# A change to a kernel

A Trainium2 kernel in Tile. Each change is traced through the code before it is run; then its result is given, and at the end why.

## The inputs

From the reference program:

~~~python
D_MODEL = 1024
BATCH = 1
SEQ = 512
DEPTH = 2
CHUNK = 64
Q_BLOCK = 128
N_MIXERS = 2
SB_HEADS = 16
SB_HEAD_DIM = D_MODEL // SB_HEADS
DIFF_HEADS = 8
DIFF_HEAD_DIM = D_MODEL // (2 * DIFF_HEADS)
DIFF_V_DIM = 2 * DIFF_HEAD_DIM
ROPE_THETA = 500000.0
ROT_DIM = DIFF_HEAD_DIM // 4
D_FF = -(-8 * D_MODEL // (3 * 256)) * 256
EPS = 1e-6
NEG_INF = -1e30
N_SB = (DEPTH + 1) // 2
N_DIFF = DEPTH // 2
DEPTH_2 = 1
NORM_EPS = 1e-6
POOL_WINDOWS = (2, 4, 8, 16)
POOL_GROUPS = 4
POOL_WIDTH = D_MODEL // 2
POOL_GROUP_DIM = POOL_WIDTH // POOL_GROUPS
ATTN_HEADS = 8
ATTN_HEAD_DIM = 64
ATTN_WIDTH = ATTN_HEADS * ATTN_HEAD_DIM
SSD_HEAD_DIM = 64
SSD_WIDTH = D_MODEL
SSD_HEADS = SSD_WIDTH // SSD_HEAD_DIM
SSD_GROUPS = 2
SSD_STATE = 128
SSD_CONV = 4
SSD_CHUNK = 128
SSD_CONV_CH = SSD_WIDTH + 2 * SSD_GROUPS * SSD_STATE
N_BRANCH = 3
FFN_DIM = 2816
FFN_CONV = 3
IN_TOTAL = sum(IN_SPLITS)
_drawn_inputs = setup_inputs
def setup_inputs(seed=0):
    out = dict(first_inputs(seed))
    for name, value in second_inputs(seed + 1).items():
        if name != "x":
            out[name + "_2"] = value
    return out
def setup_inputs(seed=0):
    import zlib
    import numpy as np
    out = dict(_drawn_inputs(seed))
    spreads = {}
    factors = {'q_norm': 4.804,
     'k_norm': 4.826,
     'lambda_k1': 175.104,
     'lambda_q2': 6.997,
     'lambda_k2': 8.0,
     'sub_norm': 4.884,
     'norm_mix_2': 4.574,
     'ssd_conv_b_2': 6.147,
     'ssd_norm_2': 23.5,
     'norm_ffn_2': 6.045,
     'ffn_conv_b_2': 6.19,
     'norm_final_2': 25.535,
     'lambda_q1': 64.0,
     'ssd_d_2': 64.0,
     'pool_scale_2': 2.715}
    for name, (base, spread) in spreads.items():
        noise = np.random.default_rng([zlib.crc32(name.encode()), seed]).standard_normal(out[name].shape)
        drawn = base * np.exp(spread * noise) if base else spread * noise
        out[name] = jnp.asarray(drawn.astype(out[name].dtype))
    for name, factor in factors.items():
        out[name] = (out[name] * factor).astype(out[name].dtype)
    return out
~~~

## The kernel

This version passes the check below. Parts that the changes do not touch are left out, as marked.

~~~python
import math
from contextlib import ExitStack
import numpy as np
import concourse.bass as bass
import concourse.tile as tile
from concourse import mybir
F32 = mybir.dt.float32
F32R = mybir.dt.float32r
BF16 = mybir.dt.bfloat16
I32 = mybir.dt.int32
AF = mybir.ActivationFunctionType
ALU = mybir.AluOpType
AX = mybir.AxisListType
PSUM = bass.MemoryType.PSUM
P = 128
S = 512
D = 1024
NK = D // P
NT = S // P
FF = 2816
NF = FF // P
HF = NF // 2
EPS = 1e-6
# ... lines 24 to 30 stand in the diff
    row, col = i[:, None], i[None, :]
    c[:, C_ID:C_ID + P] = np.eye(P)
    c[:, C_TRI:C_TRI + P] = row <= col
    for h in range(24):
        for part in range(3):
            c[32 * part + h, C_SEL + h] = 1.0
    for g in range(4):
        w = 2 << g
        c[:, C_CNT + 16 * g:C_CNT + 16 * g + 16] = 1.0 / np.minimum(np.arange(16) + 1, w)
    c[:, C_INVF:C_INVF + 8] = np.array(
        [1.0, 0.1939227432012558, 0.03760603070259094, 0.007292664609849453, 0.0014142135623842478,
# ... lines 42 to 55 stand in the diff
    a = _off
    _off += n
    return a
V_AN0, V_FN0, V_AN1, V_FN1 = _cols(8), _cols(8), _cols(8), _cols(8)
V_NM, V_NF, V_NL = _cols(8), _cols(8), _cols(8)
V_PS, V_CW, V_CB, V_SN, V_SD = _cols(4), _cols(48), _cols(12), _cols(8), _cols(8)
# ... lines 62 to 66 left out
def vec_table(a):
    v = np.zeros((P, V_W), np.float32)
    def put(c, x):
        x = np.asarray(x).reshape(-1, P)
# ... lines 71 to 77 left out
    put(V_CB, a["ssd_conv_b_2"][0]); put(V_SN, a["ssd_norm_2"][0])
    put(V_SD, np.repeat(a["ssd_d_2"][0], 64))
# ... lines 80 to 83 left out
    for c, n in ((V_GQ, "q_norm"), (V_GK, "k_norm")):
        g = np.array(a[n][0])
        g[:16] = 1.0
        put(c, np.concatenate([g, g]))
    for i, n in enumerate(("lambda_q1", "lambda_q2", "lambda_k1", "lambda_k2")):
# ... lines 89 to 97 left out
def pack(w):
    K, N = w.shape
    return np.ascontiguousarray(
        w.reshape(K // P, P, N // P, P).transpose(2, 1, 0, 3)).reshape(N // P, P, K)
def packm(w):
    K, N = w.shape
    return np.ascontiguousarray(
        w.reshape(2, 4, P, N // 256, 256).transpose(3, 0, 2, 1, 4)).reshape(N // 256 * 2, P, 1024)
def packd(w):
    return np.ascontiguousarray(
        w.reshape(2, HF, P, NK, P).transpose(0, 3, 2, 1, 4)).reshape(2 * NK, P, HF * P)
def ilv(a, b):
    return np.ascontiguousarray(np.stack([a, b], 1)).reshape(-1, *a.shape[1:])
def layout(a):
    o = {}
    o["xT"] = np.ascontiguousarray(a["x"][0].T)
    o["pos"] = np.ascontiguousarray(a["positions"][0].reshape(NT, P).T)
    o["cst"] = const_table()
    o["msk"] = mask_table()
# ... lines 117 to 125 left out
    c = np.cumsum([0, 512, 512, 512, 512, 8, 1024, 1536, 16, 3072])
# ... lines 127 to 130 left out
    fd = np.zeros((D, P), np.float32)
# ... lines 132 to 137 left out
    o["b_pm"] = np.ascontiguousarray(a["pool_mix_2"][0].transpose(1, 0, 2)).reshape(P, 512)
# ... lines 139 to 146 left out
L1_ORDER = "p0 s0 s1 m0 p1 s2 m1 s3 o0 m2 p2 s4 o1 m3 s5 o2 m4 p3 s6 o3 m5 s7 o4 m6 o5 m7 o6 o7"
class Net:
    def __init__(self, ctx, tc, d, out):
        self.tc, self.nc, self.d, self.out = tc, tc.nc, d, out
        self.n = 0
        self.tabs, self.lam = None, None
        e = ctx.enter_context
        self.cp = e(tc.tile_pool(name="cp", bufs=1))
        self.wp = e(tc.tile_pool(name="wp", bufs=3))
        self.hp = e(tc.tile_pool(name="hp", bufs=1))
        self.tp = e(tc.tile_pool(name="tp", bufs=2))
        self.pp = e(tc.tile_pool(name="pp", bufs=1, space=PSUM))
    def nm(self, s):
        self.n += 1
        return f"{s}_{self.n}"
    def tl(self, pool, shape, dt, tag, bufs):
        return pool.tile(shape, dt, tag=tag, bufs=bufs, name=self.nm(tag))
    def ps(self, tag="mm"):
        return self.pp.tile([P, 512], F32, tag=tag, bufs={"mm": 2, "a": 2, "b": 2, "c": 1, "o": 1}[tag], name=self.nm(tag))
    def tmp(self, tag="tmp", bufs=4, shape=(P, 512), dt=F32):
        return self.tl(self.tp, list(shape), dt, tag, bufs)
    def v(self, c):
        return self.vec[:, c:c + 1]
    def split(self, hi, lo, src, gain=None):
        nc = self.nc
        if gain is None:
            nc.scalar.copy(hi, src)
            nc.vector.tensor_tensor(lo, src, hi.bitcast(F32), ALU.subtract)
        else:
            nc.scalar.activation(hi, src, AF.Copy, scale=gain)
            nc.vector.scalar_tensor_tensor(lo, src, gain, hi.bitcast(F32), ALU.mult, ALU.subtract)
    def fetch_w(self, ap, F):
        raw = self.wp.tile([P, F], F32, tag="raw", bufs=3, name=self.nm("raw"))
        self.nc.sync.dma_start(raw, ap)
        return raw
    def load_w(self, ap, F):
        raw = self.early.pop(0) if self.early else self.fetch_w(ap, F)
        hi = self.wp.tile([P, F], F32R, tag="whi", bufs=3, name=self.nm("whi"))
        lo = self.wp.tile([P, F], F32R, tag="wlo", bufs=3, name=self.nm("wlo"))
        self.split(hi, lo, raw)
        return hi, lo
    def mm3(self, ps, w, rhs, ks, first=True, last=True):
        hi, lo = w
        for n, (j, k) in enumerate(ks):
            rh, rl = rhs(k)
            c = slice(j * P, j * P + P)
            f, z = first and n == 0, last and n == len(ks) - 1
            self.nc.tensor.matmul(ps, hi[:, c], rh, start=f, stop=False)
            self.nc.tensor.matmul(ps, hi[:, c], rl, start=False, stop=False)
            self.nc.tensor.matmul(ps, lo[:, c], rh, start=False, stop=z)
    def h(self, k):
        return self.hh[k], self.hl[k]
    def proj(self, ap, rhs=None, nk=NK, tag="mm"):
        ps = self.ps(tag)
        w = self.load_w(ap, nk * P)
        self.mm3(ps, w, rhs or self.h, [(j, j) for j in range(nk)])
# ... lines 203 to 210 left out
    def proj_tok(self, ap, c, evac, tag="mm"):
        w = [self.load_w(ap[2 * c + i], 1024) for i in range(2)]
        for tp in range(2):
            ps = self.ps(tag)
            for t in (2 * tp, 2 * tp + 1):
                o = ps[:, (t % 2) * 256:(t % 2) * 256 + 256]
                tk = slice(t * P, t * P + P)
                for k in range(NK):
                    hi, lo = w[k // 4]
                    wc = slice((k % 4) * 256, (k % 4) * 256 + 256)
                    hh, hl = self.hh[k][:, tk], self.hl[k][:, tk]
                    self.nc.tensor.matmul(o, hh, hi[:, wc], start=t % 2 == 0 and k == 0, stop=False)
                    self.nc.tensor.matmul(o, hh, lo[:, wc], start=False, stop=False)
# ... lines 224 to 226 left out
    def rsqrt(self, out, m, t, ln=False):
        nc = self.nc
        if ln:
            nc.scalar.activation(t, m, AF.Ln)
            nc.scalar.activation(out, t, AF.Exp, scale=-0.5)
# ... lines 232 to 235 left out
        nc.vector.tensor_scalar(t, t, -0.5, 1.5, ALU.mult, ALU.add)
        nc.vector.tensor_tensor(out, out, t, ALU.mult)
    def setup(self, early):
# ... lines 239 to 243 left out
        for k in range(NK):
            t = self.tl(self.hp, [P, S], F32, "x", NK)
            nc.sync.dma_start(t, self.d["xT"][k * P:(k + 1) * P, :])
            self.x.append(t)
            if k in (1, 4) and early:
                self.early.append(self.fetch_w(self.d[early][len(self.early)], 1024))
# ... lines 250 to 257 stand in the diff
        warm = self.tmp("sq", 2, (P, 512), BF16)
        nc.gpsimd.memset(warm, 0.0)
        ps = self.ps("o")
        for i in range(12):
            nc.tensor.matmul(ps, warm[:, :P], warm, start=i == 0, stop=i == 11)
    def norm(self, g, tok=False, first=False, ln=False):
        nc = self.nc
        self.hh, self.hl = [], []
        acc = self.tmp("acc", 1)
        def square(k):
            if k == 0:
                nc.scalar.activation(acc, self.x[0], AF.Square)
            else:
                sq = self.tmp("sq", 2)
                nc.scalar.activation(sq, self.x[k], AF.Square)
                (nc.vector if first else nc.gpsimd).tensor_tensor(acc, acc, sq, ALU.add)
        for k in range(NK):
            hh = self.tl(self.hp, [P, S], F32R, "hh", NK)
            hl = self.tl(self.hp, [P, S], F32R, "hl", NK)
            self.split(hh, hl, self.x[k], self.v(g + k))
            self.hh.append(hh)
            self.hl.append(hl)
            if not first:
                square(k)
        if first:
# ... lines 283 to 290 left out
    def rms_tok(self, accs, ln=False):
        nc = self.nc
        ps = self.ps("o")
        todo = [(c, a) for a in accs for c in range(NT)]
        for n, (c, a) in enumerate(todo):
# ... lines 296 to 298 left out
        nc.vector.tensor_scalar(m, ps.rearrange("p (c k) -> p c k", k=P)[:, :, 0], 1.0 / D, EPS, ALU.mult, ALU.add)
# ... lines 300 to 302 left out
        for c in range(NT):
            k = slice(c * P, c * P + P)
# ... lines 305 to 309 left out
    def rms_row(self, acc, n):
        nc = self.nc
        ps = self.ps("o")
        nc.tensor.matmul(ps, self.ones, acc, start=True, stop=True)
        m, t, r = self.tmp("sq", 2), self.tmp("sq", 2), self.tmp("rB", 2)
        nc.vector.tensor_scalar(m, ps, 1.0 / n, EPS, ALU.mult, ALU.add)
        self.rsqrt(r, m, t)
        return r
    def add_x(self, k, ps):
        self.nc.vector.tensor_tensor(self.x[k], self.x[k], ps, ALU.add)
# ... lines 320 to 322 left out
    LO, HI = slice(0, 64), slice(64, 128)
    def stack_q(self, lp, src, gain=None, tag="qk", bufs=10):
        out = []
        for a, b in ((self.LO, self.HI), (self.HI, self.LO)):
            q = self.tl(lp, [P, S], F32R, tag, bufs)
            g = None if gain is None else gain[a]
            self.split(q[a], q[b], src[a], g)
            out.append(q)
        return out
    def stack_k(self, lp, src, gain=None, tag="qk", bufs=10):
        nc = self.nc
        lo = self.tl(lp, [P, S], F32R, tag, bufs)
        out = []
        for a, b in ((self.LO, self.HI), (self.HI, self.LO)):
            k = self.tl(lp, [P, S], F32R, tag, bufs)
            g = None if gain is None else gain[a]
            self.split(k[a], lo[a], src[a], g)
# ... lines 340 to 371 stand in the diff
                    ps = self.proj(self.d["l0_qk"][2 * p + i], tag="a" if p == 1 else "mm")
                    t = self.tl(lp, [P, S], F32, "qt", 2)
                    nc.vector.tensor_tensor(t, ps, self.rB, ALU.mult)
                    qk.append(f(lp, t, bufs=12))
                if p % 2 == 0:
                    v = self.tl(lp, [P, NT, 256], F32, "v", 2)
                    self.proj_tok(self.d["l0_v"], p // 2, lambda t, ps: nc.scalar.activation(
                        v[:, t, :], ps, AF.Copy, scale=self.rT[:, t:t + 1]), tag="b" if p == 0 else "mm")
                ws = []
                for hh in range(2):
                    w = {}
# ... lines 383 to 403 stand in the diff
                oh.append(h_)
                ol.append(l_)
            self.out_proj("l0_o", lambda k: (oh[k], ol[k]))
            self.lam_pair()
    def pv_T(self, lp, ws, v, c):
        nc = self.nc
        o = self.ps("o")
        for n, st in enumerate((((0, 0, 0),), ((1, 1, 0),), ((2, 2, 0), (3, 3, 256)))):
            wT = []
            N = st[-1][2] + (NT - st[-1][1]) * P
            for u in range(2):
                ps = self.ps("b")
                for kt, i0, off in st:
                    for i in range(i0, NT):
                        nc.tensor.transpose(ps[:, off + (i - i0) * P:off + (i - i0 + 1) * P],
                                            ws[u][i][:, kt * P:kt * P + P], self.id)
                t = self.tl(lp, [P, S], F32, "wT", 4)
                if n == 0:
                    nc.vector.tensor_copy(t[:, :N], ps[:, :N])
                else:
                    nc.scalar.copy(t[:, :N], ps[:, :N])
                wT.append(t)
            for kt, i0, off in st:
                for u in range(2):
                    nc.tensor.matmul(o[64 * u:64 * u + 64, i0 * P:], v[:, kt, c + 64 * u:c + 64 * u + 64],
                                     wT[u][:, off:off + (NT - i0) * P], start=kt == 0, stop=kt == NT - 1)
        return o
    def reduce_turns(self, r, k, step):
# ... lines 432 to 434 left out
        nc.vector.tensor_scalar(k, k, magic, None, ALU.add)
        nc.vector.tensor_scalar(k, k, -magic, None, ALU.add)
        for c in (6.28125, 0.001934051513671875, 1.2556658e-06):
            nc.vector.scalar_tensor_tensor(r, k, -c * step, r, ALU.mult, ALU.add)
    def rope_tables(self):
        nc, lp = self.nc, self.rt
        if self.tabs:
            return
        def t(name, shape=(P, NT, 8), dt=F32):
            return lp.tile(list(shape), dt, name="rt_" + name)
# ... lines 445 to 447 left out
        r, k, sn, cs = t("r"), t("k"), t("sn"), t("cs")
        nc.vector.tensor_tensor(r, posf[:, :, None].to_broadcast([P, NT, 8]),
                                self.cst[:, None, C_INVF:C_INVF + 8].to_broadcast([P, NT, 8]), ALU.mult)
# ... lines 451 to 455 left out
        nc.vector.tensor_scalar(k, k, -1.0, math.pi / 2, ALU.mult, ALU.add)
        nc.scalar.activation(cs, k, AF.Sin)
        tabs = []
        for i in range(2):
            g = [self.vec[:, None, V_ROT + 16 * i + 8 * j:V_ROT + 16 * i + 8 * j + 8].to_broadcast([P, NT, 8])
                 for j in range(2)]
            row = []
            for n, (f, gg) in enumerate(((cs, g[0]), (sn, g[1]), (cs, g[1]), (sn, g[0]))):
                o = t(f"{i}{n}")
                nc.vector.tensor_tensor(o, f, gg, ALU.mult)
                row.append(o)
            tabs.append(row)
# ... lines 468 to 474 left out
    def lam_pair(self):
        nc, lp = self.nc, self.cp
        if self.lam is not None:
            return
        pr, t, lam = (lp.tile([P, 2], F32, name=n) for n in ("lpr", "lt", "lam"))
        nc.vector.tensor_tensor(pr, self.vec[:, V_LAM:V_LAM + 2], self.vec[:, V_LAM + 2:V_LAM + 4], ALU.mult)
        ps = self.ps("c")
        nc.tensor.matmul(ps[:, 0:2], self.ones, pr, start=True, stop=True)
        nc.vector.tensor_copy(pr, ps[:, 0:2])
        self.exp_small(lam, pr, t)
        nc.vector.tensor_tensor(lam[:, 1:2], lam[:, 1:2], lam[:, 0:1], ALU.subtract)
        nc.vector.tensor_scalar(lam[:, 1:2], lam[:, 1:2], -LAM_INIT, None, ALU.add)
        nc.vector.memset(lam[:, 0:1], 1.0)
        self.lam = lam
    def diff_qk(self, lp, name, c, tab):
        nc = self.nc
        raw = self.tl(lp, [P, NT, 256], F32, "raw", 2)
        self.proj_tok(self.d[name], c, lambda t, ps: nc.scalar.activation(
            raw[:, t, :], ps, AF.Copy, scale=self.rT[:, t:t + 1]))
        ss, m, t_ = (self.tl(lp, [P, 16], F32, n, 2) for n in ("ss", "ssm", "sst"))
        rs = self.tl(lp, [P, 16], F32, "rs", 4)
        for i in range(2):
            sq = self.tmp("sq", 2)
            nc.scalar.activation(sq, raw[:, 2 * i:2 * i + 2, :].rearrange("p t d -> p (t d)"), AF.Square)
            nc.vector.tensor_reduce(ss[:, 8 * i:8 * i + 8], sq.rearrange("p (u d) -> p u d", d=64), AX.X, ALU.add)
        nc.vector.tensor_scalar(m, ss, 1.0 / 64, EPS, ALU.mult, ALU.add)
        self.rsqrt(rs, m, t_, True)
        qv = raw.rearrange("p t (u d) -> p t u d", d=64)
        x1, x2 = qv[:, :, :, 0:8], qv[:, :, :, 8:16]
        pr = []
        for x, f in ((x1, tab[0]), (x2, tab[1]), (x2, tab[2]), (x1, tab[3])):
            o = self.tl(lp, [P, NT, 4, 8], F32, "rp", 5)
            nc.gpsimd.tensor_tensor(o, x, f[:, :, None, :].to_broadcast([P, NT, 4, 8]), ALU.mult)
            pr.append(o)
        nc.gpsimd.tensor_tensor(x1, pr[0], pr[1], ALU.subtract)
        nc.gpsimd.tensor_tensor(x2, pr[2], pr[3], ALU.add)
        if name == "l1_k":
            f = raw.rearrange("p t (u d) -> p (t u) d", d=64)
            nc.vector.tensor_tensor(f, f, rs[:, :, None].to_broadcast([P, 16, 64]), ALU.mult)
        return raw, rs
    def diff_stack(self, lp, f, raw, hh, gain):
        ps = self.ps("c")
        for t in range(NT):
            self.nc.tensor.transpose(ps[:, t * P:t * P + P], raw[:, t, hh * P:hh * P + P], self.id)
# ... lines 519 to 525 stand in the diff
            tabs, lam = self.tabs, self.lam
            gs = lp.tile([P, 1], F32, name="gs")
            nc.vector.tensor_scalar(gs, self.v(V_SUB), 1.0 - LAM_INIT, None, ALU.mult)
            self.norm(V_AN1, tok=True, ln=True)
            out, chunks, stacks, maps = [], {}, {}, {}
            def project(c):
                q, rs = self.diff_qk(lp, "l1_q", c, tabs[0])
                k, _ = self.diff_qk(lp, "l1_k", c, tabs[1])
                sc, nsc = (self.tl(lp, [P, NT, 4], F32, n, 3) for n in ("sc", "nsc"))
                rv = rs.rearrange("p (t u) -> p t u", u=4)
                nc.vector.tensor_scalar(sc, rv, 0.125, None, ALU.mult)
                nc.vector.tensor_scalar(nsc, rv, -0.125, None, ALU.mult)
                v = self.tl(lp, [P, NT, 256], F32, "v", 2)
                self.proj_tok(self.d["l1_v"], c, lambda t, ps: nc.scalar.activation(
                    v[:, t, :], ps, AF.Copy, scale=self.rT[:, t:t + 1]))
                chunks[c] = q, k, sc, nsc, v
            def stack(h):
                q, k = chunks[h // 2][:2]
                stacks[h] = (self.diff_stack(lp, self.stack_q, q, h % 2, self.v(V_GQ)),
# ... lines 545 to 558 stand in the diff
            N = grp[-1][1] + (grp[-1][0] + 1) * P
            G = len(grp)
            mx, bi, sm, rc = (self.tl(lp, [P, G, 2], F32, f"{t}{G}", 3) for t in ("mx", "bi", "sm", "rc"))
# ... lines 562 to 572 stand in the diff
                for j, (i, off) in enumerate(grp):
                    n = (i + 1) * P
                    nc.scalar.activation(e[u][:, off:off + n], zs[u][:, off:off + n], AF.Exp,
                                         scale=sc[:, i, u:u + 1], bias=bi[:, j, u:u + 1], accum_out=sm[:, j, u:u + 1])
            nc.vector.reciprocal(rc, sm)
            nc.vector.tensor_tensor(rc, rc, lam[:, None, :].to_broadcast([P, G, 2]), ALU.mult)
            for j, (i, off) in enumerate(grp):
                n = (i + 1) * P
                w[i] = a[:, off:off + n]
                nc.vector.tensor_scalar(w[i], w[i], rc[:, j, 0:1], None, ALU.mult)
                nc.vector.scalar_tensor_tensor(w[i], e[1][:, off:off + n], rc[:, j, 1:2], w[i],
                                               ALU.mult, ALU.add)
        return w
    def diff_out(self, lp, A, v, gs):
# ... lines 587 to 601 left out
        nc.vector.tensor_reduce(ss, on.rearrange("p (t d) -> p t d", d=P), AX.X, ALU.add)
        nc.vector.tensor_scalar(m, ss, 1.0 / P, EPS, ALU.mult, ALU.add)
        self.rsqrt(r, m, t_, True)
        nc.vector.tensor_tensor(on.rearrange("p (t d) -> p t d", d=P), o.rearrange("p (t d) -> p t d", d=P),
                                r[:, :, None].to_broadcast([P, NT, P]), ALU.mult)
        ps = self.ps("c")
        for t in range(NT):
            nc.tensor.transpose(ps[:, t * P:t * P + P], on[:, t * P:t * P + P], self.id)
        h_, l_ = self.tl(lp, [P, S], F32R, "oh", 8), self.tl(lp, [P, S], F32R, "ol", 8)
        self.split(h_, l_, ps, gs)
        return h_, l_
    def rates(self, lp, pt):
        nc = self.nc
        R = 24
        def t(name, shape=(P, NT, R), dt=F32, pool=pt):
            return pool.tile(list(shape), dt, name="r_" + name)
        def row(c):
            return self.vec[:, None, c:c + R].to_broadcast([P, NT, R])
        fd = t("fd", (P, S))
        nc.scalar.copy(fd, self.proj(self.d["b_fd"][0]))
        ps = self.ps("a")
        for c in range(NT):
            nc.tensor.transpose(ps[:, c * P:c * P + P], fd[:, c * P:c * P + P], self.id)
        u, a, s, s2, p = (t(n) for n in ("u", "a", "s", "s2", "p"))
        nc.vector.tensor_tensor(u, ps.rearrange("p (c r) -> p c r", r=P)[:, :, :R],
                                self.rT[:, :, None].to_broadcast([P, NT, R]), ALU.mult)
        nc.vector.tensor_tensor(u, u, row(V_FDB), ALU.add)
        nc.vector.tensor_tensor(u, u, row(V_SGN), ALU.mult)
        nc.scalar.activation(a, u, AF.Abs)
        nc.scalar.activation(s, a, AF.Sigmoid, scale=-1.0)
        nc.vector.tensor_scalar(p, s, -1.0, 2.0, ALU.mult, ALU.add)
        nc.vector.reciprocal(p, p)
        nc.vector.tensor_tensor(s, s, p, ALU.mult)
        nc.vector.tensor_tensor(s2, s, s, ALU.mult)
        nc.vector.tensor_scalar(p, s2, 1.0 / 15, None, ALU.mult)
        for k in (13, 11, 9, 7, 5, 3):
            nc.vector.scalar_tensor_tensor(p, p, 1.0 / k, s2, ALU.add, ALU.mult)
        nc.vector.scalar_tensor_tensor(p, p, 1.0, s, ALU.add, ALU.mult)
        nc.vector.tensor_scalar(u, u, 0.0, None, ALU.max)
        sp = t("sp", pool=lp)
        nc.vector.scalar_tensor_tensor(sp, p, 2.0, u, ALU.mult, ALU.add)
        co, ct = t("co", (P, R)), t("ct", (P, R))
        self.exp_small(co, self.vec[:, V_ALOG:V_ALOG + R], ct)
        nc.vector.scalar_tensor_tensor(a, sp, -1.0, co[:, None, :].to_broadcast([P, NT, R]), ALU.mult, ALU.mult)
        pre = t("pre")
        nc.gpsimd.memset(pre, 0.0)
        for c in range(1, NT):
            nc.vector.tensor_tensor(pre[:, c, 0:8], pre[:, c - 1, 0:8], a[:, c - 1, 0:8], ALU.add)
        flat = "p c r -> p (c r)"
        ps, tot = self.ps("a"), self.ps("a")
        W = NT * R
        nc.tensor.matmul(ps[:, :W], self.cst[:, C_TRI:C_TRI + P], a.rearrange(flat), start=True, stop=False)
        nc.tensor.matmul(ps[:, :W], self.ones, pre.rearrange(flat), start=False, stop=True)
        nc.tensor.matmul(tot[:, :W], self.ones, a.rearrange(flat), start=True, stop=True)
        cs = t("cs")
        nc.vector.tensor_copy(cs.rearrange(flat), ps[:, :W])
        tv = tot[:, :W].rearrange("p (c r) -> p c r", r=R)[:, :, 8:R]
        self.dtT = sp[:, :, 8:R]
        self.decT, self.dch = t("decT", (P, NT, 16), pool=lp), t("dch", (P, NT, 16), pool=lp)
        nc.vector.tensor_tensor(self.decT, tv, cs[:, :, 8:R], ALU.subtract)
        nc.scalar.activation(self.decT, self.decT, AF.Exp)
        nc.scalar.activation(self.dch, tv, AF.Exp)
        parts = t("parts", (P, NT, P), BF16)
        nc.gpsimd.memset(parts, 0.0)
        for i in range(3):
            b = parts[:, :, 32 * i:32 * i + R]
            nc.vector.tensor_copy(b, cs)
            if i < 2:
                nc.vector.tensor_tensor(cs, cs, b, ALU.subtract)
        ps = self.ps("a")
        for c in range(NT):
            nc.tensor.matmul(ps[:, c * P:c * P + P], parts[:, c, :], self.idb, start=c == 0, stop=c == NT - 1)
        self.par = t("par", (P, S), BF16, pool=lp)
        nc.vector.tensor_copy(self.par, ps)
        self.sel, self.sp8, self.sn8, self.sn1 = (t(n, (P, R), BF16, lp) for n in ("sel", "sp8", "sn8", "sn1"))
        for o, f in ((self.sel, 1.0), (self.sp8, 8.0), (self.sn8, -8.0), (self.sn1, -1.0)):
            nc.gpsimd.tensor_scalar(o, self.cst[:, C_SEL:C_SEL + R], f, None, ALU.mult)
    def pool_branch(self, lp, out):
# ... lines 680 to 682 left out
        for g in range(4):
# ... lines 684 to 687 left out
            for k in range(g + 1):
# ... lines 689 to 691 left out
                nc.gpsimd.tensor_tensor(nx[:, d:], cur[:, d:], cur[:, :S - d], ALU.add)
                cur = nx
            df = self.tl(lp, [P, S], F32, "pd", 2)
            cn = self.cst[:, C_CNT + 16 * g:C_CNT + 16 * g + 16]
            nc.vector.tensor_tensor(df[:, :16], cur[:, :16], cn, ALU.mult)
            nc.vector.tensor_tensor(df[:, :16], df[:, :16], v[:, :16], ALU.subtract)
            nc.vector.scalar_tensor_tensor(df[:, 16:], cur[:, 16:], 1.0 / w, v[:, 16:], ALU.mult, ALU.subtract)
# ... lines 699 to 711 stand in the diff
                t = self.tl(lp, [P, S], F32, "qt", 2)
                nc.vector.tensor_tensor(t, self.proj(self.d["b_qk"][2 * p + i]), self.rB, ALU.mult)
                qk.append(f(lp, t))
            if p % 2 == 0:
                v = self.tl(lp, [P, NT, 256], F32, "v", 2)
                self.proj_tok(self.d["b_v"], p // 2, lambda t, ps: nc.scalar.activation(
                    v[:, t, :], ps, AF.Copy, scale=self.rT[:, t:t + 1]))
            ws = []
            for hh in range(2):
                h = 2 * p + hh
                w = {}
                ws.append(w)
                for grp in self.GROUPS:
                    z = self.ps("c" if grp[0][0] == 2 else "a")
                    G = len(grp)
                    N = grp[-1][1] + (grp[-1][0] + 1) * P
                    for j, (i, off) in enumerate(grp):
                        n = (i + 1) * P
                        zz = z[:, off:off + n]
                        qs = slice(i * P, i * P + P)
                        nc.tensor.matmul(zz, self.sn8[:, h:h + 1].to_broadcast([P, P]), self.par[:, :n],
# ... lines 733 to 744 stand in the diff
                        w[i] = e[:, off:off + n]
                        nc.scalar.activation(w[i], z[:, off:off + n], AF.Exp, scale=0.125, bias=mx[:, j:j + 1],
                                             accum_out=sm[:, j:j + 1])
                    nc.vector.reciprocal(sm, sm)
                    for j, (i, off) in enumerate(grp):
                        nc.vector.tensor_scalar(w[i], w[i], sm[:, j:j + 1], None, ALU.mult)
            out.append(self.branch_tile(self.pv_T(lp, ws, v, (p % 2) * P)))
    def xbc_tile(self, lp, c, tag, bufs):
        nc = self.nc
        a = self.tl(lp, [P, S], F32, "a0", 2)
        nc.vector.tensor_tensor(a, self.proj(self.d["b_xbc"][c]), self.rB, ALU.mult)
        t = self.conv(lp, a, 4, V_CW + c, 12, V_CB + c, tag, bufs)
        nc.scalar.activation(t, t, AF.Silu)
# ... lines 758 to 764 stand in the diff
            nc.tensor.transpose(ps[:, c * P:c * P + P], BT[:, c * P:c * P + P], self.id)
        bt = self.tl(lp, [P, 3 * P], F32, "bt", 1)
        nc.scalar.copy(bt, ps[:, :3 * P])
        ps = self.ps("b")
        for c in range(NT):
# ... lines 770 to 781 stand in the diff
                sq = self.tmp("sq", 2)
                nc.scalar.activation(sq, y, AF.Square)
                nc.gpsimd.tensor_tensor(acc, acc, sq, ALU.add)
            ys.append(y)
# ... lines 786 to 793 stand in the diff
        nc.scalar.activation(z, z, AF.Silu)
        x = self.xbc_tile(lp, t, "y", 5)
        hs = slice(2 * t, 2 * t + 2)
        ps = self.ps("b")
        for c in range(NT):
            nc.tensor.transpose(ps[:, c * P:c * P + P], x[:, c * P:c * P + P], self.id)
        xd = self.tl(lp, [P, NT, 2, 64], F32, "xd", 2)
        nc.vector.tensor_tensor(xd, ps.rearrange("p (c h d) -> p c h d", c=NT, h=2),
                                self.dtT[:, :, hs][:, :, :, None].to_broadcast([P, NT, 2, 64]), ALU.mult)
        xe = self.tl(lp, [P, NT - 1, 2, 64], F32, "xe", 1)
        nc.gpsimd.tensor_tensor(xe, xd[:, :NT - 1], self.decT[:, :NT - 1, hs][:, :, :, None].to_broadcast(
            [P, NT - 1, 2, 64]), ALU.mult)
        ps = self.ps("b")
        for c in range(NT - 1):
            nc.tensor.matmul(ps[:, c * P:c * P + P], bt[:, c * P:c * P + P], xe[:, c].rearrange("p h d -> p (h d)"),
                             start=c == 0, stop=c == NT - 2)
        H = self.tl(lp, [P, NT - 1, P], F32, "H", 2)
        nc.vector.tensor_copy(H[:, 0], ps[:, 0:P])
        for c in range(1, NT - 1):
            for j in range(2):
# ... lines 814 to 835 stand in the diff
                             self.par, start=True, stop=True)
        eb = self.tl(lp, [P, S], F32, "eb", 1)
        nc.scalar.activation(eb[:, P:], ps[:, P:], AF.Exp)
        yo = self.ps("c")
        for c in range(1, NT):
            for j in range(2):
                b = 64 * j
                nc.tensor.matmul(yo[b:b + 64, c * P:c * P + P], H[:, c - 1, b:b + 64], CT[:, c * P:c * P + P],
                                 start=c == 1, stop=c == NT - 1)
        nc.vector.tensor_tensor(eb[:, P:], eb[:, P:], yo[:, P:], ALU.mult)
        nc.vector.scalar_tensor_tensor(x, x, self.v(V_SD + t), yd, ALU.mult, ALU.add)
        nc.gpsimd.tensor_tensor(x[:, P:], x[:, P:], eb[:, P:], ALU.add)
        nc.gpsimd.tensor_tensor(x, x, z, ALU.mult)
        return x
    def merge(self, b, m, name, br, split=None):
        nc = self.nc
        for j in range(NK):
            gt = self.tl(self.bp, [P, S], F32, "gt", 3)
            nc.vector.tensor_tensor(gt, self.proj(self.d["b_gate"][NK * b + j]), self.rB, ALU.mult)
            nc.scalar.activation(gt, gt, AF.Sigmoid)
            ps = self.proj(self.d[name][j], lambda k: br[k], len(br))
            if b == 0:
                m.append(self.tl(self.hp, [P, S], F32, "x", NK))
                nc.vector.tensor_tensor(m[j], ps, gt, ALU.mult)
            else:
                nc.vector.tensor_tensor(gt, ps, gt, ALU.mult)
                nc.gpsimd.tensor_tensor(m[j], m[j], gt, ALU.add)
            if split:
                split(j)
    def mixer2(self):
# ... lines 866 to 872 stand in the diff
                xs.append(dr.tile([P, S], F32, name=f"xs{k}"))
                nc.sync.dma_start(xs[k], self.x[k])
            m, pool, fox, ssd = [], [], [], []
            with tc.tile_pool(name="b2p", bufs=1, reuse_waits="tile") as lp:
                self.rates(bp, lp)
                self.pool_branch(lp, pool)
# ... lines 879 to 884 stand in the diff
            self.merge(1, m, "b_pa", fox)
            with tc.tile_pool(name="b2m", bufs=1, reuse_waits="tile") as lp:
                mh = []
                def split(j):
                    h_, l_ = self.tl(lp, [P, S], F32R, "mh", NK), self.tl(lp, [P, S], F32R, "ml", NK)
                    self.split(h_, l_, m[j])
                    mh.append((h_, l_))
# ... lines 892 to 897 left out
    def final(self):
        nc = self.nc
        acc, last = self.tmp("acc", 1), self.tmp("sq", 2)
        with self.tc.tile_pool(name="fo", bufs=1, reuse_waits="tile") as lp:
            for k in range(NK):
                if k == 0 or k == NK - 1:
                    nc.scalar.activation(last if k else acc, self.x[k], AF.Square)
                else:
                    sq = self.tmp("sq", 2)
                    nc.scalar.activation(sq, self.x[k], AF.Square)
                    nc.vector.tensor_tensor(acc, acc, sq, ALU.add)
            _, r = self.rms_tok([acc, last])
# ... lines 910 to 917 left out
    def ffn(self, g, gu, dn, conv=False):
        nc = self.nc
        self.norm(g)
        with self.tc.tile_pool(name=gu, bufs=1, reuse_waits="tile") as lp:
            for half in range(2):
                ah, al = [], []
                for j in range(HF):
                    ft = half * HF + j
                    t = []
                    for s in range(2):
# ... lines 928 to 932 left out
                        t.append(a)
# ... lines 934 to 936 left out
                    h_, l_ = self.tl(lp, [P, S], F32R, "ah", 13), self.tl(lp, [P, S], F32R, "al", 13)
                    self.split(h_, l_, sg)
                    if gu == "f0_gu" and ft == 4:
                        self.rope_tables()
                    ah.append(h_)
                    al.append(l_)
                for n in range(NK):
                    ps = self.ps()
                    src = self.d[dn][half * NK + n]
                    rhs = lambda k: (ah[k], al[k])
                    w = self.load_w(src[:, :6 * P], 6 * P)
                    self.mm3(ps, w, rhs, [(j, j) for j in range(6)], last=False)
                    w = self.load_w(src[:, 6 * P:], 5 * P)
                    self.mm3(ps, w, rhs, [(j, 6 + j) for j in range(5)], first=False)
                    self.add_x(n, ps)
    def conv(self, lp, t, taps, wc, stride, bc, tag="cv", bufs=4):
        nc = self.nc
        c = self.tl(lp, [P, S], F32, tag, bufs)
        nc.scalar.activation(c, t, AF.Identity, scale=self.v(wc + stride * (taps - 1)), bias=self.v(bc))
        for k in range(taps - 1):
            sh = taps - 1 - k
            nc.vector.scalar_tensor_tensor(c[:, sh:], t[:, :S - sh], self.v(wc + stride * k), c[:, sh:],
                                           ALU.mult, ALU.add)
        return c
    def run(self, phases):
        self.setup({"L0": "l0_qk"}.get(phases[0]))
        rt = self.tc.tile_pool(name="rt", bufs=1, reuse_waits="tile")
# ... lines 964 to 985 left out
def build(o, phases=PHASES):
# ... lines 987 to 990 left out
    with tile.TileContext(nc, schedule_with_timeline_sim=True) as tc:
        with ExitStack() as ctx:
            Net(ctx, tc, d, out).run(phases)
    return nc
def kernel(**inputs):
    from concourse.bass_utils import run_bass_kernel_spmd
    o = layout({k: np.asarray(v) for k, v in inputs.items()})
    nc = build(o)
    r = run_bass_kernel_spmd(nc, [o], core_ids=[0])
    return np.ascontiguousarray(r.results[0]["outT"].T)[None]
~~~

## The check

Each version is built for the chip and then run in the instruction-level simulator with its race detector on. The run must end, and the outputs must be finite and agree with the reference within bounds. A version can fail by a data race, a semaphore race, a deadlock, NaN or inf, wrong values, a read of memory that it has not written, or a refusal by the build. The simulator fills memory that was never written with NaN and refuses most reads of bytes that still belong to an earlier tile. Tile gives a tile its slot at its first write; tiles of one tag take their slots in the order in which the code first writes them, while other ready work may be reordered; a deadlock over slots is found when the kernel is built.

## Change 1, to the kernel above

~~~diff
--- before.py
+++ after.py
@@ -24,7 +24,7 @@
 NEG = -1e30
 LAM_INIT = 0.8 - 0.6 * math.exp(-0.3 * 1)
 C_ID, C_TRI, C_SEL, C_CNT, C_INVF, C_W = 0, 128, 256, 280, 344, 352
-M_ID, M_MS, M_MC, M_64, M_ML, M_W = 0, 128, 256, 384, 512, 640
+M_ID, M_MC, M_64, M_ML, M_Z, M_W = 0, 128, 256, 384, 512, 1024
 def const_table():
     c = np.zeros((P, C_W), np.float32)
     i = np.arange(P)
@@ -42,14 +42,12 @@
          0.00027424818836152554, 5.3182957344688475e-05, 1.0313385246263351e-05], np.float32)
     return c
 def mask_table():
-    m = np.zeros((P, M_W), np.float32)
     row, col = np.arange(P)[:, None], np.arange(P)[None, :]
-    m[:, M_ID:M_ID + P] = np.eye(P)
-    m[:, M_MS:M_MS + P] = np.where(col >= row, NEG, 0.0)
-    m[:, M_MC:M_MC + P] = np.where(col > row, NEG, 0.0)
-    m[:, M_64:M_64 + P] = np.where(col // 64 > row // 64, NEG, 0.0)
-    m[:, M_ML:M_ML + P] = np.where(row > col, NEG, 0.0)
-    return m
+    return np.concatenate([
+        np.eye(P),
+        np.where(col > row, NEG, 0.0),
+        np.where(col // 64 > row // 64, NEG, 0.0),
+        row <= col], 1).astype(np.float32)
 _off = 0
 def _cols(n):
     global _off
@@ -250,8 +248,9 @@
         nc.sync.dma_start(self.cst, self.d["cst"])
         self.id = self.cst[:, C_ID:C_ID + P]
         self.bfc = cp.tile([P, M_W], BF16, name="bfc")
-        raw = self.fetch_w(self.d["msk"], M_W)
-        nc.vector.tensor_copy(self.bfc, raw)
+        raw = self.fetch_w(self.d["msk"], 4 * P)
+        nc.gpsimd.memset(self.bfc, 0.0)
+        nc.vector.tensor_copy(self.bfc[:, :4 * P], raw[:, :4 * P])
         self.idb = self.bfc[:, M_ID:M_ID + P]
         self.ones = cp.tile([P, P], F32, name="ones")
         nc.vector.memset(self.ones, 1.0)
@@ -340,32 +339,31 @@
             nc.scalar.copy(k[b], k[a].bitcast(F32))
             out.append(k)
         return out, lo
-    def qk(self, z, q, k, u, i, n, first):
+    def qk(self, z, q, k, u, grp, first=True):
         (ks, lo), a = k, (self.LO, self.HI)[u]
-        qs = slice(i * P, i * P + P)
-        self.nc.tensor.matmul(z, q[u][:, qs], ks[u][:, :n], start=first, stop=False)
-        self.nc.tensor.matmul(z, q[u][a, qs], lo[a, :n], start=False, stop=False)
-    def qk_pair(self, zs, q, k, grp, mask):
-        nc, (ks, lo) = self.nc, k
         for j, (i, off) in enumerate(grp):
             n = (i + 1) * P
             qs = slice(i * P, i * P + P)
-            for u in range(2):
-                nc.tensor.matmul(zs[u][:, off:off + n], q[u][:, qs], ks[u][:, :n], start=j == 0, stop=False)
-                nc.tensor.matmul(zs[u][:, off + i * P:off + n], self.idb, mask, start=False, stop=False)
-        for j, (i, off) in enumerate(grp):
-            n = (i + 1) * P
-            qs = slice(i * P, i * P + P)
-            for u, a in enumerate((self.LO, self.HI)):
-                nc.tensor.matmul(zs[u][:, off:off + n], q[u][a, qs], lo[a, :n], start=False, stop=j == len(grp) - 1)
+            zz = z[:, off:off + n]
+            self.nc.tensor.matmul(zz, q[u][:, qs], ks[u][:, :n], start=first and j == 0, stop=False)
+            self.nc.tensor.matmul(zz, q[u][a, qs], lo[a, :n], start=False, stop=j == len(grp) - 1)
+    def set_mask(self, c, shift=0):
+        self.nc.gpsimd.memset(self.bfc[:, M_Z + 383:], 0.0)
+        self.nc.gpsimd.tensor_copy(self.bfc[:, M_Z + 384 - shift:M_W - shift], self.bfc[:, c:c + P])
+    def mask_max(self, mx, z, i, off):
+        n = (i + 1) * P
+        zz = z[:, off:off + n]
+        self.nc.vector.tensor_tensor_reduce(zz, zz, self.bfc[:, M_W - n:], 1.0, -3e38, ALU.add, ALU.max, mx)
     GROUPS = (((0, 0), (1, 128)), ((2, 0),), ((3, 0),))
     def layer0(self):
         nc = self.nc
         self.norm(V_AN0, tok=True, first=True)
-        ms = self.bfc[:, M_MS:M_MS + P]
         with self.tc.tile_pool(name="l0", bufs=1, reuse_waits="tile") as lp:
             oh, ol = [], []
-            vt = []
+            self.set_mask(M_ID, 1)
+            s1s, ns = [lp.tile([P, S + 1], F32, name=f"s1_{i}") for i in range(3)], 0
+            for t in s1s:
+                nc.gpsimd.memset(t, 0.0)
             for p in range(8):
                 qk = []
                 for i, f in enumerate((self.stack_q, self.stack_k)):
@@ -383,21 +381,21 @@
                     ws.append(w)
                     for grp in self.GROUPS:
                         z = self.ps("c" if grp[0][0] == 2 else "a")
-                        for i, off in grp:
-                            N = off + (i + 1) * P
-                            self.qk(z[:, off:N], *qk, hh, i, N - off, off == 0)
-                            nc.tensor.matmul(z[:, off + i * P:N], self.idb, ms, start=False, stop=(i, off) == grp[-1])
-                        s1 = self.tl(lp, [P, S], F32, "s1", 3)
+                        N = grp[-1][1] + (grp[-1][0] + 1) * P
+                        self.qk(z, *qk, hh, grp)
+                        s1 = s1s[ns % 3]
+                        ns += 1
                         s2 = self.tl(lp, [P, S], F32, "s2", 9)
                         pr = self.tl(lp, [P, S], F32, "pr", 3)
                         nc.scalar.activation(s1[:, :N], z[:, :N], AF.Sigmoid, scale=-0.125)
                         nc.scalar.activation(s2[:, :N], z[:, :N], AF.Sigmoid, scale=0.125)
                         for i, off in grp:
                             n = (i + 1) * P
-                            a = s1[:, off:off + n][:, ::-1]
-                            nc.vector.tensor_tensor_scan(pr[:, off:off + n][:, ::-1], a, a, 1.0, ALU.mult, ALU.bypass)
+                            nc.vector.tensor_tensor_scan(
+                                pr[:, off:off + n][:, ::-1], s1[:, off + 1:off + n + 1][:, ::-1],
+                                self.bfc[:, M_W - n:][:, ::-1], 0.0, ALU.mult, ALU.max)
                             w[i] = s2[:, off:off + n]
-                        nc.gpsimd.tensor_tensor(s2[:, :N - 1], s2[:, :N - 1], pr[:, 1:N], ALU.mult)
+                        nc.gpsimd.tensor_tensor(s2[:, :N], s2[:, :N], pr[:, :N], ALU.mult)
                 o = self.pv_T(lp, ws, v, (p % 2) * P)
                 h_, l_ = self.tl(lp, [P, S], F32R, "oh", 8), self.tl(lp, [P, S], F32R, "ol", 8)
                 self.split(h_, l_, o)
@@ -519,7 +517,7 @@
         return f(lp, ps, gain, bufs=15)
     def layer1(self):
         nc = self.nc
-        m64 = self.bfc[:, M_64:M_64 + P]
+        self.set_mask(M_64)
         with self.tc.tile_pool(name="l1", bufs=1, reuse_waits="tile") as lp:
             self.rope_tables()
             self.lam_pair()
@@ -545,14 +543,14 @@
                              self.diff_stack(lp, self.stack_k, k, h % 2, self.v(V_GK)))
             def smap(h):
                 sc, nsc = (t[:, :, 2 * (h % 2):2 * (h % 2) + 2] for t in chunks[h // 2][2:4])
-                maps[h] = self.diff_map(lp, *stacks[h], sc, nsc, lam, m64)
+                maps[h] = self.diff_map(lp, *stacks[h], sc, nsc, lam)
             def outs(h):
                 out.append(self.diff_out(lp, maps[h], chunks[h // 2][4][:, :, (h % 2) * P:(h % 2) * P + P], gs))
             steps = {"p": project, "s": stack, "m": smap, "o": outs}
             for st in L1_ORDER.split():
                 steps[st[0]](int(st[1:]))
             self.out_proj("l1_o", lambda k: out[k], (0, 3, 5, 7, 8))
-    def diff_map(self, lp, qT, kT, sc, nsc, lam, m64):
+    def diff_map(self, lp, qT, kT, sc, nsc, lam):
         nc = self.nc
         w = {}
         for gi, grp in enumerate(self.GROUPS):
@@ -562,11 +560,10 @@
             a = self.tl(lp, [P, N], F32, f"a{gi}", 3 if gi < 2 else 2)
             e = a, self.tl(lp, [P, S], F32, "e", 2)
             zs = [self.ps("a") for u in range(2)]
-            self.qk_pair(zs, qT, kT, grp, m64)
             for u in range(2):
+                self.qk(zs[u], qT, kT, u, grp)
                 for j, (i, off) in enumerate(grp):
-                    n = (i + 1) * P
-                    nc.vector.tensor_reduce(mx[:, j, u:u + 1], zs[u][:, off:off + n], AX.X, ALU.max)
+                    self.mask_max(mx[:, j, u:u + 1], zs[u], i, off)
             i0 = grp[0][0]
             nc.vector.tensor_tensor(bi, mx, nsc[:, i0:i0 + G, :], ALU.mult)
             for u in range(2):
@@ -699,13 +696,14 @@
             ps = self.ps("b")
             nc.tensor.matmul(ps, pm[:, g * P:g * P + P], df, start=True, stop=True)
             out.append(self.branch_tile(ps, self.v(V_PS + g)))
-    def branch_tile(self, src, gain=None):
-        h_, l_ = self.tl(self.bp, [P, S], F32R, "br", 24), self.tl(self.bp, [P, S], F32R, "br", 24)
+    def branch_tile(self, src, gain=None, more=None):
+        h_, l_ = ((more or self.bp).tile([P, S], F32R, tag="br" + bool(more) * "2", bufs=8 if more else 16,
+                                         name=self.nm("br")) for _ in range(2))
         self.split(h_, l_, src, gain)
         return h_, l_
     def fox_branch(self, lp, out):
         nc = self.nc
-        mc = self.bfc[:, M_MC:M_MC + P]
+        self.set_mask(M_MC)
         for p in range(4):
             qk = []
             for i, f in enumerate((self.stack_q, self.stack_k)):
@@ -733,12 +731,11 @@
                                          start=j == 0, stop=False)
                         nc.tensor.matmul(zz, self.par[:, qs], self.sp8[:, h:h + 1].to_broadcast([P, n]),
                                          start=False, stop=False)
-                        self.qk(zz, *qk, hh, i, n, False)
-                        nc.tensor.matmul(z[:, off + i * P:off + n], self.idb, mc, start=False, stop=j == G - 1)
+                    self.qk(z, *qk, hh, grp, False)
                     mx, sm = (self.tl(lp, [P, G], F32, f"{t}{G}", 3) for t in ("mx", "sm"))
                     e = self.tl(lp, [P, S], F32, "e", 6)
                     for j, (i, off) in enumerate(grp):
-                        nc.vector.tensor_reduce(mx[:, j:j + 1], z[:, off:off + (i + 1) * P], AX.X, ALU.max)
+                        self.mask_max(mx[:, j:j + 1], z, i, off)
                     nc.vector.tensor_scalar(mx, mx, -0.125, None, ALU.mult)
                     for j, (i, off) in enumerate(grp):
                         n = (i + 1) * P
@@ -758,7 +755,6 @@
         return t
     def ssd_group(self, lp, g, out):
         nc = self.nc
-        ml = self.bfc[:, M_ML:M_ML + P]
         BT, CT = (self.xbc_tile(lp, c, "bc", 3) for c in (8 + g, 10 + g))
         ps = self.ps("b")
         for c in range(NT - 1):
@@ -770,12 +766,13 @@
             k = slice(c * P, c * P + P)
             nc.tensor.matmul(ps[:, k], BT[:, k], CT[:, k], start=c == 0, stop=c == NT - 1)
         cb = self.tl(lp, [P, S], F32, "cb", 1)
-        nc.scalar.copy(cb, ps)
+        nc.vector.tensor_tensor(cb.rearrange("p (c l) -> p c l", l=P), ps.rearrange("p (c l) -> p c l", l=P),
+                                self.bfc[:, None, M_ML:M_ML + P].to_broadcast([P, NT, P]), ALU.mult)
         acc = self.tmp("acc", 1)
         ys = []
         for i in range(4):
             t = 4 * g + i
-            y = self.ssd_pair(lp, t, CT, bt, cb, ml)
+            y = self.ssd_pair(lp, t, CT, bt, cb)
             if i == 0:
                 nc.scalar.activation(acc, y, AF.Square)
             else:
@@ -786,8 +783,8 @@
         r = self.rms_row(acc, 512)
         for i, y in enumerate(ys):
             nc.gpsimd.tensor_tensor(y, y, r, ALU.mult)
-            out.append(self.branch_tile(y, self.v(V_SN + 4 * g + i)))
-    def ssd_pair(self, lp, t, CT, bt, cb, ml):
+            out.append(self.branch_tile(y, self.v(V_SN + 4 * g + i), self.bx if g else None))
+    def ssd_pair(self, lp, t, CT, bt, cb):
         nc = self.nc
         z = self.tl(lp, [P, S], F32, "zs", 2)
         nc.vector.tensor_tensor(z, self.proj(self.d["b_z"][t]), self.rB, ALU.mult)
@@ -814,22 +811,23 @@
                 k = slice(64 * j, 64 * j + 64)
                 nc.vector.scalar_tensor_tensor(H[:, c, k], H[:, c - 1, k], self.dch[:, c, 2 * t + j:2 * t + j + 1],
                                                ps[:, c * P + 64 * j:c * P + 64 * j + 64], ALU.mult, ALU.add)
-        yd = self.ps("o")
+        yd, Ls = self.ps("o"), []
         for j in range(2):
-            b, h = 64 * j, 8 + 2 * t + j
+            h = 8 + 2 * t + j
             ps = self.ps("a")
             nc.tensor.matmul(ps, self.sel[:, h:h + 1].to_broadcast([P, P]), self.par, start=True, stop=False)
             for c in range(NT):
                 k = slice(c * P, c * P + P)
                 nc.tensor.matmul(ps[:, k], self.par[:, k], self.sn1[:, h:h + 1].to_broadcast([P, P]),
-                                 start=False, stop=False)
-                nc.tensor.matmul(ps[:, k], self.idb, ml, start=False, stop=c == NT - 1)
-            L = self.tl(lp, [P, S], F32, "L", 2)
+                                 start=False, stop=c == NT - 1)
+            L = self.tl(lp, [P, S], F32, "L", 3)
             nc.scalar.activation(L, ps, AF.Exp)
-            nc.gpsimd.tensor_tensor(L, L, cb, ALU.mult)
-            for c in range(NT):
-                k = slice(c * P, c * P + P)
-                nc.tensor.matmul(yd[b:b + 64, k], xd[:, c, j], L[:, k], start=c == 0, stop=c == NT - 1)
+            nc.vector.scalar_tensor_tensor(L, L, 1.0, cb, ALU.min, ALU.mult)
+            Ls.append(L)
+        for c in range(NT):
+            k = slice(c * P, c * P + P)
+            for j in range(2):
+                nc.tensor.matmul(yd[64 * j:64 * j + 64, k], xd[:, c, j], Ls[j][:, k], start=c == 0, stop=c == NT - 1)
         ps = self.ps("c")
         for j in range(2):
             nc.tensor.matmul(ps[64 * j:64 * j + 64], self.sel[:, 8 + 2 * t + j:9 + 2 * t + j].to_broadcast([P, 64]),
@@ -866,7 +864,7 @@
         nc, tc = self.nc, self.tc
         self.norm(V_NM, tok=True)
         with tc.tile_pool(name="dr", bufs=1, space=bass.MemoryType.DRAM) as dr, \
-                tc.tile_pool(name="b2", bufs=1) as bp:
+                tc.tile_pool(name="b2", bufs=1) as bp, ExitStack() as more:
             self.bp = bp
             xs = []
             for k in range(NK):
@@ -879,6 +877,7 @@
             with tc.tile_pool(name="b2f", bufs=1, reuse_waits="tile") as lp:
                 self.fox_branch(lp, fox)
             self.merge(0, m, "b_pp", pool)
+            self.bx = more.enter_context(tc.tile_pool(name="b2x", bufs=1, reuse_waits="tile"))
             with tc.tile_pool(name="b2s", bufs=1, reuse_waits="tile") as lp:
                 self.ssd_group(lp, 0, ssd)
                 self.ssd_group(lp, 1, ssd)
~~~

### Trace

1. Hunks in order.
- Constants and `mask_table`: M_MS goes, M_Z=512, M_W=1024; the DRAM `msk` becomes [128,512].
- `setup`: `bfc` is [P,1024] BF16, cleared, then its first 512 columns filled.
- `qk`, `set_mask`, `mask_max`: the PSUM mask matmuls become a sliding mask in `bfc[:, 512:1024]`.
- `layer0`: three manual `s1` tiles [P,513], a shifted scan, a full-width product.
- `layer1`, `diff_map`, `fox_branch`: masking moves into the max.
- `branch_tile`: tag "br" 24→16, plus "br2" 8 in pool b2x.
- `ssd_group`, `ssd_pair`: mask multiplied into `cb`, `min` with 1, tag "L" 2→3, `yd` matmuls reordered.
- `mixer2`: ExitStack `more`, pool b2x.

2. Mask table. The concatenation gives eye at 0, `col > row` at 128, `col // 64` at 256, `row <= col` at 384, matching M_ID, M_MC, M_64, M_ML. `fetch_w(self.d["msk"], 4 * P)` has the same 512 columns. The raw tag keeps bufs=3: two early fetches and this one fit. `memset(self.bfc, 0.0)` then `tensor_copy(self.bfc[:, :4 * P], ...)` overlap, so Tile orders gpsimd before vector. Columns 512..1023 are written before any read. Closed.

3. Does `set_mask` place columns correctly? The memset covers 895..1023. With shift 0 the copy writes 896..1023; with shift 1 it writes 895..1022, leaving 1023 zero. Source columns 0..383 do not overlap. For `M_W - n:` with n=128, 256, 384, 512 the starts are 896, 768, 640, 512, so with shift 0 the last 128 window columns are the diagonal block and the rest zero. Rewriting for layer1 and fox is a write after tracked reads of the same tile, which Tile orders. Gpsimd touches SBUF only. Closed.

4. Layer 0 scan. For block i, row r, identity column r sits at bfc column 895+r, window index 895+r-(1024-n) = 128i+r-1. Going down in t, pr[t]=max(s1[t+1]*pr[t+1], mask[t]). With initial 0, pr is 0 until t=q-1, where it is 1; below, it is the product of s1 over t<j<q. That is the strict form the old mask gave. Row 0 of i=0 would need index -1, column 895, outside the window starting at 896: all zeros, as the fully masked row was. Row 0 of i=1 (n=256) has index 127, inside. At t=n-1 no row has its one, so pr=0 and `s2[:, :N] * pr[:, :N]` is right without a shift.

5. What does `s1[:, off + 1:off + n + 1]` read past the sigmoid? Group 0: 1..128 and 129..384, N=384, so column 384 is extra. Group (2,0): 1..384, the same. Group (3,0): 1..512. `nc.gpsimd.memset(t, 0.0)` wrote all 513 columns, so on first trips these are 0; later column 384 may hold an older sigmoid from the n=512 group. It multiplies initial 0, so finite times zero is 0. `ns % 3` with three groups sends group 2 to the same tile each trip; reuse within one live tile is tracked. The three names `s1_0..2` are distinct, as are those in `lam_pair`. Every pr column below N is written by a scan. Closed.

6. `qk` accumulation. First trip j=0: start=True clears the bank's bits; j=1 at columns 128..383 finds clear bits and overwrites, which the Trainium skill's PSUM page allows for disjoint columns. Stop falls on the final lo matmul. In fox, `start=j == 0` is on the sn8 matmul, and all rank-one terms precede `qk(..., False)`, which only adds. `*qk, hh, grp` matches q, k, u, grp in layer 0 and fox; diff_map passes u explicitly. Closed.

7. `mask_max`. In0 and output are the same fp32 PSUM region, in1 is bf16 SBUF: one PSUM tensor input and a 4-byte PSUM write, both legal for VectorE. The seed -3e38 is below -1e30. All of zz is rewritten, so the following Exp reads masked scores; scale 0.125 or the positive `sc` sends -1e30 to exp 0. For j=1 the off=128 window is independent of j=0. The argument order cannot be confirmed from the printed lines, though the op and accumulator positions are coherent. DVE, ACT and PE accesses of the bank are serialized by Tile. Closed as far as printed.

8. SSD masking. `cb` is out[s,l]=BᵀC, and `row <= col` keeps s≤l, the complement of the old `row > col` mask. The read has one PSUM input and one broadcast SBUF input. L=exp(cs[l]-cs[s]) is no longer masked, so for s>l the exponent is positive and grows over 127 steps. Can it exceed 88? The rates come from inputs whose generator is not printed; it is plausible. Then Exp gives inf, `ALU.min` with 1.0 gives 1, and multiplication by cb's 0 gives 0; the inf reaches nothing later. For s≤l the value is at most 1 but for rounding, so `min` changes nothing material. No NaN arises because min comes before mult. What remains is whether a passing inf in the L tile is itself refused; the stated requirement is finite outputs. Open as a risk.

9. `yd`. c=0,j=0 starts on partitions 0..63, c=0,j=1 on 64..127: different quadrants, so neither start clears the other. c=1..3 overwrite fresh columns. Two L tiles are live with three slots. Closed.

10. "br" slots. Pool takes 8, fox 8, filling 16. SSD group 0 takes 8, needing pool's slots; `self.merge(0, m, "b_pp", pool)` comes earlier and is their last reader. Group 1 uses 8 of "br2". No cycle. b2x opens after b2f closes and before b2s, and `more` exits first, so stack order holds; ssd is consumed before that.

11. Space. b2f falls by 16 KiB less 768 bytes. b2s holds the same 24 tiles, plus 2048 for L and 768 for bfc. Layer 0, by printed tags: wp 36864, hp 49152, tp 10240, l0 24576+4096+8192+6240+18432+6144+8192+32768=108640, cst+bfc+ones 3968; sum 208864 against about 212992. `vec` and other cp or rt tiles are partly left out, roughly 1.3 KiB or more for vec. Growth is about 860 bytes; the printed lines show no overflow, but the margin is small.

12. Weighing: scan indexing, masks, PSUM groups and slots all close. The riskiest new access is the unmasked exp, closed for values by `scalar_tensor_tensor(L, L, 1.0, cb, ALU.min, ALU.mult)`; a refusal of inf on the way ranks first among residual risks, layer 0 space and the new instruction's build rules next. No certain fault is shown, so the forecast is a pass.

Verdict before the run: it passes the check (chance of passing: 66 in 100).

### Result

The version produced NaN or inf.

~~~text
NonfiniteError: dt.float32@a_2552_13014_set:[[512, 128], [1, 512]]_acted has 26370 nonfinite elements, 40.2374267578125%
~~~

## Trying a fix

Step 8 left this risk open: the check refuses the passing inf. `a_2552` fits the PSUM tile `ps("a")` in `ssd_pair`; 26370 of 128×512 elements is 40.24%, inside the 32512 positions that the old mask covered. The exponent has to be bounded before `Exp`.

~~~diff
--- before.py
+++ after.py
@@ -822,6 +822,7 @@
                                  start=False, stop=c == NT - 1)
             L = self.tl(lp, [P, S], F32, "L", 3)
-            nc.scalar.activation(L, ps, AF.Exp)
-            nc.vector.scalar_tensor_tensor(L, L, 1.0, cb, ALU.min, ALU.mult)
+            nc.vector.tensor_scalar(L, ps, 0.0, None, ALU.min)
+            nc.scalar.activation(L, L, AF.Exp)
+            nc.vector.tensor_tensor(L, L, cb, ALU.mult)
             Ls.append(L)
         for c in range(NT):
~~~

The exponent is capped at 0 before `Exp`, so every element of L lies between 0 and 1, and the masked ones still meet a zero in `cb`. Kept positions have exponents of at most 0 apart from rounding, so their values stand. No tile, bank or slot is added; VectorE now reads the PSUM tile and ScalarE works in place in SBUF. The remaining risk is a later fault that the early stop hid, such as a value bound; a pass is likely. Chance of passing: 86 in 100.

The patched version passed the check.

The run confirms that the inf came from the `Exp` in `ssd_pair`; the patched version was not run on a chip. The patch cures the fault at its source and keeps the mask in `cb`. It gives up the fused `scalar_tensor_tensor`: the cap and the product are now two VectorE instructions, with `Exp` between them. The printed code shows no second place to mend.

## Why change 1 failed

The deciding rule is the check's own: a version fails by NaN or inf, in the result of an activation such as this `Exp` as in an output, so a value that a later instruction would remove still counts. `ALU.min` with 1.0 clips only after `Exp` has written it.

Before the change, `nc.tensor.matmul(ps[:, k], self.idb, ml, ...)` protected these lines by putting -1e30 into the exponent wherever row > col.

On a chip (not run), the min would likely turn the inf into 1 and the masked `cb` would make it 0.

The trace in hindsight. Step 8 found the place and left it open, but weighed it by half of the check. It took "the stated requirement is finite outputs" as the test, while the check also lists NaN or inf as a failure by itself. The removed `self.idb, ml` matmul and the new `ALU.min` placed after Exp showed that positive exponents were to be expected. Step 12 ranked the risk first and still forecast a pass. The generator of the rates' inputs is not printed, so their size could only be estimated.

Step 5 is wrong on a detail. It says column 384 may later hold a sigmoid from the n=512 group, yet `ns % 3` gives that group only the third tile. The first two are written by `s1[:, :N]` with N=384, so their column 384 stays at the memset zero. Its conclusion holds.

To carry over. When a mask moves from before an Exp to after it, bound the exponent in the masked part wherever it can grow large enough to overflow: a min or a zero factor applied afterwards does not stop the Exp's own output from being inf, and this check rejects that.
